# A change to a kernel

A Trainium2 kernel in Tile. Each change is traced through the code before it is run; then its result is given, and at the end why.

## The inputs

From the reference program:

~~~python
D_MODEL = 1024
BATCH = 1
SEQ = 512
DEPTH = 1
D_MIX = D_MODEL
D_S5 = D_MIX // 2
S5_GROUP = 16
N_S5_GROUPS = D_S5 // S5_GROUP
S5_STATE = 64
D_GDN = D_MIX - D_S5
GDN_HEAD_DIM = 128
N_GDN_HEADS = D_GDN // GDN_HEAD_DIM
CONV_WIDTH = 4
CHUNK = 64
D_IN = D_S5 + 4 * D_GDN + 2 * N_GDN_HEADS
N_EXPERT_GROUPS = 4
EXPERTS_PER_GROUP = 8
N_EXPERTS = N_EXPERT_GROUPS * EXPERTS_PER_GROUP
TOP_K_IN_GROUP = 2
D_EXPERT = D_MODEL // 4
N_MOD = 6
EPS = 1e-6
DEPTH_2 = 2
N_META = 16
BLOCK = 128
PAD = BLOCK - N_META
D_RNN = D_MODEL
LRU_BLOCKS = 8
LRU_BS = D_RNN // LRU_BLOCKS
LRU_C = 8.0
CONV_A = 4
N_Q_HEADS = 16
N_KV_HEADS = 2
HEAD_DIM = 64
Q_PER_KV = N_Q_HEADS // N_KV_HEADS
WINDOW = 128
Q_DIM = N_Q_HEADS * HEAD_DIM
KV_DIM = N_KV_HEADS * HEAD_DIM
EVEN_IN = 2 * D_RNN + Q_DIM + 2 * KV_DIM
EVEN_MIX = D_RNN + Q_DIM
D_SSM = 2 * D_MODEL
SSD_HEADDIM = 64
SSD_HEADS = D_SSM // SSD_HEADDIM
SSD_GROUPS = 8
SSD_HPG = SSD_HEADS // SSD_GROUPS
SSD_STATE = 128
CONV_C = 4
def setup_inputs(seed=0):
    out = dict(first_inputs(seed))
    for name, value in second_inputs(seed + 1).items():
        if name != "x":
            out[name + "_2"] = value
    return out
def setup_inputs(seed=0):
    import zlib
    import numpy as np
    out = dict(_drawn_inputs(seed))
    spreads = {}
    factors = {'norm1_g': 3.403,
     'lam_re': 64.0,
     'log_step': 101.464,
     's5_b_re': 158.568,
     's5_b_im': 150.832,
     's5_c_re': 167.456,
     's5_c_im': 157.536,
     'w_glu': 2.837,
     'b_glu': 64.0,
     'gdn_norm_g': 3.889,
     'l0_lru_b_a_2': 33.578,
     'l0_lru_b_x_2': 8.0,
     'l0_ffn_conv_b_2': 5.375,
     'l1_ssm_conv_b_2': 7.726,
     'l1_ffn_conv_b_2': 8.0,
     'norm2_g': 6.214,
     'lam_im': 35.304}
    for name, (base, spread) in spreads.items():
        noise = np.random.default_rng([zlib.crc32(name.encode()), seed]).standard_normal(out[name].shape)
        drawn = base * np.exp(spread * noise) if base else spread * noise
        out[name] = jnp.asarray(drawn.astype(out[name].dtype))
    for name, factor in factors.items():
        out[name] = (out[name] * factor).astype(out[name].dtype)
    return out
~~~

## The kernel

This version passes the check below. Parts that the changes do not touch are left out, as marked.

~~~python
from contextlib import ExitStack, contextmanager
import concourse.bass as bass
import concourse.tile as tile
from concourse import mybir
F32 = mybir.dt.float32
F32R = mybir.dt.float32r
BF16 = mybir.dt.bfloat16
I32 = mybir.dt.int32
U32 = mybir.dt.uint32
AF = mybir.ActivationFunctionType
ALU = mybir.AluOpType
AX = mybir.AxisListType
PSUM = bass.MemoryType.PSUM
DRAM = bass.MemoryType.DRAM
EPS = 1e-6
# ... lines 16 to 22 left out
class Stream:
    def __init__(self, kb, ra=4, sa=2):
        self.kb, self.ra, self.sa = kb, ra, sa
# ... lines 26 to 29 left out
    def plan(self, name, ap, split=True, width=128):
        self.units.append((name, ap, split, width))
# ... lines 32 to 41 left out
    def _split(self):
        i = self.ns
        name, ap, split, width = self.units[i]
        t, n = self.raw.pop(i)
# ... lines 46 to 56 left out
    def ensure(self, i):
        last = len(self.units) - 1
        while self.nd <= min(i + self.ra, last):
            self._load()
        if self.stop is not None:
            last = min(last, self.stop - 1)
        while self.ns <= min(i + self.sa, last):
            self._split()
    def take(self, name):
# ... lines 66 to 69 left out
        return self.parts.pop(i)
class PE:
    def __init__(self, tc):
        self.tc, self.fixed, self.last = tc, False, None
    def _add(self, ins):
        if self.fixed:
            if self.last is not None:
# ... lines 77 to 81 left out
    def fix(self, on):
        self.fixed, self.last = on, None
    def matmul(self, *a, **k):
        return self._add(self.tc.nc.tensor.matmul(*a, **k))
    def transpose(self, *a, **k):
        return self._add(self.tc.nc.tensor.transpose(*a, **k))
class KB:
# ... lines 89 to 113 left out
    def later(self, n):
        self.tc.cur_priority += n
        yield
        self.tc.cur_priority -= n
    def name(self, s):
        self.uid += 1
        return f"{s}_{self.uid}"
    def ps(self, tag="acc"):
        return self.pp.tile([128, self.nb, 512], F32, tag=tag, bufs=self.nps[tag], name=self.name("ps"))
    def aux(self):
        return self.ps("aux")
    def bank(self, tag):
        return self.pp.tile([128, 512], F32, tag=tag, bufs=self.nps[tag], name=self.name("pb"))
    def sb(self, shape, dt, tag, bufs):
        return self.sp.tile(shape, dt, tag=tag, bufs=bufs, name=self.name(tag))
    def phase(self, name):
        return self.tc.tile_pool(name=name, bufs=1, reuse_waits="tile")
    def x8(self, dt=F32):
        return self.sb([128, 8, T2], dt, "x8", 4)[:, :, :self.T]
    def row(self, pool, tag, bufs, dt=F32):
        return pool.tile([128, self.T], dt, tag=tag, bufs=bufs, name=self.name(tag))
    def consts(self, vecs, cst):
# ... lines 136 to 140 left out
        self.ident = self.C("ident")
# ... lines 142 to 155 left out
    def mm_step(self, ps, w, xh, xl, j, k, first, last):
# ... lines 157 to 159 left out
        for i, (t0, n) in enumerate(self.H):
            mm(ps[:m, i, :n], wh, xh(k)[:, t0:t0 + n], start=first, stop=False)
        for i, (t0, n) in enumerate(self.H):
            mm(ps[:m, i, :n], wh, xl(k)[:, t0:t0 + n], start=False, stop=False)
        for i, (t0, n) in enumerate(self.H):
            mm(ps[:m, i, :n], wl, xh(k)[:, t0:t0 + n], start=False, stop=last)
    def gemm(self, xh, xl, jobs, group=2, fine=False):
        i = 0
        while i < len(jobs):
            g = jobs[i:i + group]
            i += len(g)
            group_now = len(g)
            group = 1
            if group_now > 1:
                ws = [self.S.take(u[0][0]) for u, _ in g]
                pss = [self.ps() for _ in g]
                n = g[0][0][0][1]
                for k in range(n):
                    for w, ps in zip(ws, pss):
                        self.mm_step(ps, w, xh, xl, k, k, k == 0, k == n - 1)
                        if fine:
                            yield False
                for (u, evac), ps in zip(g, pss):
                    evac(ps)
                    yield True
            else:
                units, evac = g[0]
                ps = self.ps()
                tot = sum(n for _, n in units)
                k = 0
                for nm, n in units:
                    w = self.S.take(nm)
                    for j in range(n):
                        self.mm_step(ps, w, xh, xl, j, k, k == 0, k == tot - 1)
                        if fine:
                            yield False
                        k += 1
                evac(ps)
                yield True
    def square_into(self, acc, src, first, eng=None):
        nc = self.nc
        if first:
            nc.scalar.activation(acc, src, AF.Square)
            return
        t = self.sb([128, self.T], F32, "sq", 2)
        if len(acc.shape) == 3:
            t = self.hv(t)
# ... lines 207 to 212 stand in the diff
        if T % 128:
            starts.append(T - 128)
        m = len(starts)
        ps = self.aux()
        for c, s in enumerate(starts):
# ... lines 218 to 225 stand in the diff
        t = self.sb([128, 32], F32, "r1", 2)[:, :m]
        r = self.sb([128, 32], F32, "r2", 2)[:, :m]
        nc.gpsimd.tensor_tensor(r0, ms, self.C("mhalf")[:, :m], op=ALU.pow)
        nc.vector.tensor_tensor(t, r0, r0, op=ALU.mult)
        nc.vector.tensor_tensor(t, t, ms, op=ALU.mult)
        nc.vector.tensor_scalar(t, t, -0.5, 1.5, op0=ALU.mult, op1=ALU.add)
        nc.vector.tensor_tensor(r, r0, t, op=ALU.mult)
        return r
    def bcast(self, r, starts):
        nc = self.nc
        ps = self.aux()
        done = 0
        for c, s in enumerate(starts):
            e = s + 128
            while done < e:
                hi = done // self.H[0][1]
                off = done - hi * self.H[0][1]
                n = min(e - done, self.H[0][1] - off)
                self.pe.matmul(ps[:, hi, off:off + n], r[:, c:c + 1].to_broadcast([128, 128]),
                                 self.ident[:, done - s:done - s + n], start=True, stop=True)
                done += n
        return ps
    def residual(self, y, rps, h, gpre):
        nc = self.nc
        xh, xl = self.x8(F32R), self.x8(F32R)
        acc = self.sb([128, self.T], F32, "acc", 2)
# ... lines 252 to 262 left out
    def rstd_sb(self, acc, n):
        rp = self.rstd(acc, n)
        r = self.sb([128, self.T], F32, "rstd", 1)
        self.nc.scalar.activation(self.hv(r), self.pv(rp), AF.Copy)
# ... lines 267 to 281 left out
def ffn(kb, pool, lay, xh, xl, acc, state):
# ... lines 283 to 287 left out
    def conv_in(q, ps):
        x = kb.row(pool, "fx", 2)
        nc.vector.tensor_tensor(kb.hv(x), kb.pv(ps), kb.hv(box["r"]), op=ALU.mult)
        a = kb.row(pool, "fa", 3)
# ... lines 292 to 297 left out
        def f(ps):
            if "r" not in box:
                box["r"] = kb.rstd_sb(acc, D)
            a = conv_in(c, ps)
            nc.scalar.activation(a, a, AF.Gelu_apprx_tanh)
            gcur[c] = a
        return f
    def evac_u(c):
        def f(ps):
            a = conv_in(22 + c, ps)
            g = gcur.pop(c)
            nc.vector.tensor_tensor(a, a, g, op=ALU.mult)
            ah[c] = kb.row(pool, "ah", 12, F32R)
            al[c] = kb.row(pool, "al", 12, F32R)
            nc.scalar.activation(ah[c], a, AF.Copy)
            nc.vector.tensor_tensor(al[c], a, f32(ah[c]), op=ALU.subtract)
        return f
    def upjobs(cs):
        for c in cs:
            yield [(f"{lay}u{c}", 8)], evac_g(c)
            yield [(f"{lay}u{22 + c}", 8)], evac_u(c)
    yacc = kb.sb([128, T], F32, "acc", 2)
    kb.psum(3, 1)
    def evac_d(hf, m):
        def f(ps):
            y = box["y"]
            if hf == 0:
                nc.scalar.activation(kb.hv(y[:, m]), kb.pv(ps), AF.Copy)
                return
            nc.vector.tensor_tensor(kb.hv(y[:, m]), kb.pv(ps), kb.hv(y[:, m]), op=ALU.add)
            kb.square_into(yacc, y[:, m], m == 0)
            nc.scalar.activation(y[:, m], y[:, m], AF.Copy, scale=kb.V(f"{lay}_ffn_post_norm", m))
        return f
    X = (lambda k: xh[:, k], lambda k: xl[:, k])
    yield from kb.gemm(*X, list(upjobs(range(12))), group=2)
    y = box["y"] = kb.x8()
    state["y"] = lambda k: y[:, k]
    for hf in range(2):
        base = hf * 11
        jobs = [([(f"{lay}d{hf}{m}a", 6), (f"{lay}d{hf}{m}b", 5)], evac_d(hf, m)) for m in range(8)]
        yield from kb.gemm(lambda k: ah[base + k], lambda k: al[base + k], jobs, group=1)
        if hf == 0:
            yield from kb.gemm(*X, list(upjobs(range(12, 22))), group=1)
# ... lines 341 to 355 left out
    ts, tt, stt = kb.nc.vector.tensor_scalar, kb.nc.vector.tensor_tensor, kb.nc.vector.scalar_tensor_tensor
# ... lines 357 to 364 left out
        tt(out, out, r, op=ALU.mult)
# ... lines 366 to 369 left out
    tt(out, out, i.bitcast(F32), op=ALU.mult)
    ts(n, x, -87.3, None, op0=ALU.is_ge)
    tt(out, out, n, op=ALU.mult)
GELU_C = 0.7978845608028654
def gelu2(kb, out, x, t):
    nc = kb.nc
    nc.scalar.activation(t, x, AF.Square)
# ... lines 377 to 380 left out
def softplus(kb, out, x, t1, t2, t3):
    nc = kb.nc
    nc.scalar.activation(t1, x, AF.Abs)
    nc.scalar.activation(t1, t1, AF.Exp, scale=-1.0)
# ... lines 385 to 401 left out
def l0_mixer(kb, pool, xh, xl, acc, state):
# ... lines 403 to 405 left out
    X = (lambda k: xh[:, k], lambda k: xl[:, k])
    def lru(dt=F32):
        return kb.row(pool, "lru", 14, dt)
# ... lines 409 to 411 left out
    def load_wax(h):
        for w, n in enumerate(("l0_lru_w_a", "l0_lru_w_x")):
# ... lines 414 to 434 left out
    def evac_xr(j):
        def f(ps):
            if j % 4 == 0:
                load_wax(j // 4)
            x = kb.row(pool, "tx", 2)
            scaled(ps, x)
            c = kb.row(pool, "tc", 2)
            cw = lambda t: kb.V("l0_lru_conv_w", t * 8 + j)
            nc.scalar.activation(c, x, AF.Identity, bias=kb.V("l0_lru_conv_b", j), scale=cw(3))
            for s in (1, 2, 3):
                nc.vector.scalar_tensor_tensor(c[:, s:], x[:, :-s], cw(3 - s), c[:, s:], op0=ALU.mult, op1=ALU.add)
            if j % 2 == 0:
                R2[j // 2] = pt([128, 2, T], "S", 3)
            r = R2[j // 2][:, j % 2]
            mn = kb.row(pool, "tm", 1)
            U[j] = lru()
            for w, b in ((0, "l0_lru_b_a"), (1, "l0_lru_b_x")):
                for t0, n in kb.H:
                    p = kb.bank("g")[:, :n]
                    t = slice(t0, t0 + n)
                    nc.tensor.matmul(p, wax[w][:, 128 * (j % 4):128 * (j % 4) + 128], c[:, t], start=True, stop=True)
                    if w == 0:
                        nc.scalar.activation(mn[:, t], p, AF.Relu, bias=nb[:, j:j + 1], scale=-1.0)
                        nc.scalar.activation(r[:, t], p, AF.Abs, bias=kb.V(b, j))
                    else:
                        nc.scalar.activation(U[j][:, t], p, AF.Tanh, bias=hb[:, j:j + 1], scale=0.5)
            nc.scalar.activation(r, r, AF.Tanh, scale=0.5)
            nc.scalar.activation(mn, mn, AF.Exp, scale=-1.0)
            nc.vector.scalar_tensor_tensor(r, r, 1.0, mn, op0=ALU.add, op1=ALU.mult)
            nc.vector.scalar_tensor_tensor(U[j], U[j], 1.0, c, op0=ALU.add, op1=ALU.mult)
        return f
    def recurrence(js):
        A = {}
        R = R2[js[0] // 2]
        for j in js:
            A[j] = lru()
            r = R[:, j % 2]
            nc.scalar.activation(A[j], r, AF.Exp, scale=cneg(j))
            nc.scalar.activation(r, r, AF.Tanh, scale=cpos(j))
            q = kb.row(pool, "tm", 1)
            nc.scalar.activation(q, A[j], AF.Square)
# ... lines 476 to 480 left out
    khl = [pt([128, T], "khl", 2, F32R) for _ in range(2)]
# ... lines 482 to 487 left out
    def evac_k(ps):
        x = kb.row(pool, "tx", 2)
        scaled(ps, x)
        hilo(khl[0], khl[1], x)
    def evac_v(ps):
        scaled(ps, vf)
        p = kb.bank("g")
        nc.tensor.transpose(p[:16, :128], vf[:, 0:16], kb.ident)
        nc.scalar.activation(vmeta, p[:16, :128], AF.Copy)
    def evac_q(j):
        def f(ps):
            x = kb.row(pool, "tx", 2)
            scaled(ps, x)
            hilo(qh[:, j], ql[:, j], x)
        return f
    def heads3(dst, j, kv, t0, n, kk, N):
        r = slice(kv * 64, kv * 64 + 64)
        for i, (q, k) in enumerate(((qh, 0), (qh, 1), (ql, 0))):
# ... lines 506 to 509 left out
    def attention_meta():
        P = pt([128, 2, 16], "mP", 1)
        ps = [kb.bank("t") for _ in range(2)]
# ... lines 513 to 524 left out
        nc.vector.tensor_reduce(st[:, 0], P, axis=AX.X, op=ALU.max)
        nc.vector.tensor_tensor(st[:, 0], st[:, 0], s8, op=ALU.max)
        nc.vector.tensor_scalar(st[:, 1], st[:, 0], -0.125, None, op0=ALU.mult)
        for kv in range(2):
            nc.scalar.activation(P[:, kv], P[:, kv], AF.Exp, bias=st[:, 1, kv:kv + 1], scale=0.125,
                                 accum_out=st[:, 2, kv:kv + 1])
        nc.vector.tensor_tensor(s8, s8, st[:, 0], op=ALU.subtract)
        nc.scalar.activation(s8, s8, AF.Exp, scale=0.125)
# ... lines 533 to 535 left out
        ps = kb.bank("t").rearrange("p (a b) -> p a b", a=2)
        for kv in range(2):
            nc.vector.tensor_scalar(P[:, kv], P[:, kv], st[:, 3, kv:kv + 1], None, op0=ALU.mult)
            nc.tensor.transpose(ps[:16, kv, :128], P[:, kv], kb.ident)
# ... lines 540 to 547 left out
    def attention_block(i):
# ... lines 549 to 552 left out
        if lo > NMETA:
            kk = [pt([128, 256], "kcat", 2, F32R) for _ in range(2)]
# ... lines 555 to 563 left out
        ps = kb.bank("t")
        vh, vl = pt([128, 2, 128], "vh", 2, F32R), pt([128, 2, 128], "vl", 2, F32R)
        for c in ch:
            nc.tensor.transpose(ps[:kc[c], 128 * c:128 * c + 128], vv[:, 128 * c:128 * c + kc[c]], kb.ident)
# ... lines 568 to 571 left out
    def softmax(blk, kv, j0):
        t0, n, nk, kk, kc, ch, vh, vl, dist = blk
        S = pt([128, 4, 248], "S", 3)
# ... lines 575 to 584 left out
        nc.vector.tensor_reduce(m, S[:n, :, :nk], axis=AX.X, op=ALU.max)
# ... lines 586 to 588 left out
        for q in range(4):
            nc.scalar.activation(S[:n, q, :nk], S[:n, q, :nk], AF.Exp, bias=negm[:, q:q + 1], scale=0.125,
                                 accum_out=sm_[:, q:q + 1])
        nc.scalar.activation(es, es, AF.Exp, scale=0.125)
# ... lines 593 to 597 left out
    def values(blk, kv, j0, S):
        t0, n, nk, kk, kc, ch, vh, vl, dist = blk
        ph, pl = {}, {}
        for c in ch:
            ph[c], pl[c] = pt([128, 416], "ph", 3, F32R), pt([128, 416], "pl", 3, F32R)
            ps = kb.bank("t")
            for q in range(4):
                nc.tensor.transpose(ps[:kc[c], n * q:n * q + n], S[:n, q, 128 * c:128 * c + kc[c]], kb.ident[:n, :n])
# ... lines 606 to 608 left out
        for x, (v, p, c) in enumerate(terms):
# ... lines 610 to 614 left out
    def attention():
        todo = None
        for i in range(len(QB)):
            blk = attention_block(i)
            for kv in range(2):
                for j0 in (0, 4):
                    S = softmax(blk, kv, j0)
                    if todo:
                        values(*todo)
                    todo = (blk, kv, j0, S)
                    yield
        values(*todo)
        yield
    def evac_gate(j):
        def f(ps):
            x, q = kb.row(pool, "tx", 2), kb.row(pool, "tc", 2)
            scaled(ps, x)
            gelu2(kb, x, x, q)
            nc.vector.scalar_tensor_tensor(U[j], x, 0.5, U[j], op0=ALU.mult, op1=ALU.mult)
        return f
    kb.psum(2, 1, g=2)
    for j, _ in enumerate(kb.gemm(*X, [([(f"xr{j}", 8)], evac_xr(j)) for j in range(8)], group=2)):
        if j % 2 == 1:
            recurrence(range(j - 1, j + 1))
        yield
    yield from kb.gemm(*X, [([("k", 8)], evac_k), ([("v", 8)], evac_v)] +
                       [([(f"q{j}", 8)], evac_q(j)) for j in range(8)], group=1)
    kb.psum(2, 0, s=2, t=2)
    attention_meta()
    yacc = kb.sb([128, T], F32, "acc", 2)
    y = {}
    def evac_oa(m):
        def f(ps):
            y[m] = lru()
            nc.scalar.activation(kb.hv(y[m]), kb.pv(ps), AF.Copy)
        return f
    def evac_ob(m):
        def f(ps):
            nc.vector.tensor_tensor(kb.hv(y[m]), kb.pv(ps), kb.hv(y[m]), op=ALU.add)
            kb.square_into(yacc, y[m], m == 0)
            nc.scalar.activation(y[m], y[m], AF.Copy, scale=kb.V("l0_mix_post_norm", m))
        return f
    def rest():
        yield from kb.gemm(*X, [([(f"ga{j}", 8)], evac_gate(j)) for j in range(8)], group=1)
# ... lines 659 to 661 left out
        yield from kb.gemm(lambda k: yah[:, k], lambda k: yal[:, k],
                           [([(f"l0o0{m}", 8)], evac_oa(m)) for m in range(8)], group=1)
    fg = rest()
    for x, _ in enumerate(attention()):
        if x % 5 != 4:
            next(fg, None)
        yield
    yield from fg
    kb.psum(3, 1)
    yield from kb.gemm(lambda k: qh[:, k], lambda k: ql[:, k], [([(f"l0o1{m}", 8)], evac_ob(m)) for m in range(8)],
                       group=1)
# ... lines 673 to 688 left out
def l1_mixer(kb, pool, dram, xh, xl, acc, state):
    nc = kb.nc
    kb.psum(2, 1, s=2)
# ... lines 692 to 695 left out
    def row():
        return kb.row(pool, "row", 12)
    def scaled(ps, dst, m=128):
# ... lines 699 to 709 left out
    def evac_dt(ps):
        r = [row()[:32] for _ in range(6)]
# ... lines 712 to 716 left out
        nc.scalar.activation(na, kb.V("l1_a_log")[:32], AF.Exp)
        nc.vector.tensor_scalar(t1, sp, na, -1.0, op0=ALU.mult, op1=ALU.mult)
        for t0, n in CK:
            nc.vector.tensor_tensor_scan(cs[:, t0:t0 + n], kb.C("ones1")[:32].to_broadcast([32, n]), t1[:, t0:t0 + n],
                                         0.0, op0=ALU.mult, op1=ALU.add)
            nc.scalar.activation(t2[:, t0:t0 + n], cs[:, t0:t0 + n], AF.Exp, bias=cs[:, t0 + n - 1:t0 + n], scale=-1.0)
        nc.scalar.dma_start(cs_d, cs)
        nc.vector.tensor_tensor(t2, t2, sp, op=ALU.mult)
        nc.scalar.activation(t3, cs, AF.Exp)
# ... lines 726 to 728 left out
        for a, src in enumerate((sp, t2, cs)):
            for c, (t0, n) in enumerate(CK):
                nc.tensor.transpose(p4[:n, a, c], src[:, t0:t0 + n], kb.ident[:32, :32])
# ... lines 732 to 735 left out
    def evac_conv(key, q):
        def f(ps):
            x = kb.row(pool, "tx", 2)
            scaled(ps, x)
            c = row()
            cw = lambda t: kb.V("l1_ssm_conv_w", t * 32 + q)
            nc.scalar.activation(c, x, AF.Identity, bias=kb.V("l1_ssm_conv_b", q), scale=cw(3))
            for s in (1, 2, 3):
                nc.vector.scalar_tensor_tensor(c[:, s:], x[:, :-s], cw(3 - s), c[:, s:], op0=ALU.mult, op1=ALU.add)
            nc.scalar.activation(c, c, AF.Silu)
            R[key] = c
        return f
    def evac_z(q):
        def f(ps):
            c = row()
            scaled(ps, c)
            nc.scalar.activation(c, c, AF.Silu)
            R["z", q] = c
        return f
    def jobs():
        yield [("dt", 8)], evac_dt
        for g in range(8):
            yield [(f"B{g}", 8)], evac_conv(("B", g), 16 + g)
            yield [(f"C{g}", 8)], evac_conv(("C", g), 24 + g)
            for i in range(2):
                yield [(f"x{2 * g + i}", 8)], evac_conv(("x", 2 * g + i), 2 * g + i)
            for i in range(2):
                yield [(f"z{2 * g + i}", 8)], evac_z(2 * g + i)
    P = {}
    def prep(g):
        cd = pt([128, 4, 3], "cd", 2)
        P["cd", g] = cd
        for i in range(2):
# ... lines 769 to 776 left out
            for c, (t0, n) in enumerate(CK):
# ... lines 778 to 780 left out
            nc.scalar.activation(d[:, :, :L0], d[:, :, :L0], AF.Exp)
            nc.scalar.activation(d[:L1, :, L0:], d[:L1, :, L0:], AF.Exp)
            nc.scalar.activation(cd[:, 2 * i:2 * i + 2], bc[:, :, 227:428:100], AF.Exp)
            P["d", g, i] = d
    yh, yl = {}, {}
    Y = [kb.x8() for _ in range(2)]
    def ssd(g):
        B, C = R.pop(("B", g)), R.pop(("C", g))
        xs = [R.pop(("x", 2 * g + i)) for i in range(2)]
        ps = kb.bank("s").rearrange("p (c n) -> p c n", c=4)
        Bt = pt([128, 4, 128], "Bt", 1)
        for c in range(4):
            t0, n = CK[c]
            nc.tensor.transpose(ps[:n, c], B[:, t0:t0 + n], kb.ident)
        nc.scalar.activation(Bt[:, 0], ps[:, 0], AF.Copy)
        nc.scalar.activation(Bt[:L1, 1:], ps[:L1, 1:], AF.Copy)
        ps = kb.aux().rearrange("p a b -> p (a b)")[:, 84:84 + T]
# ... lines 798 to 808 left out
        for i in range(2):
            nc.tensor.transpose(p0[:, 128 * i:128 * i + 128], xs[i][:, :L0], kb.ident)
# ... lines 811 to 815 left out
        for i in range(2):
            p1 = kb.bank("s").rearrange("p (c n) -> p c n", c=4)
            for c in range(1, 5):
                t0, n = CK[c]
                nc.tensor.transpose(p1[:n, c - 1], xs[i][:, t0:t0 + n], kb.ident)
# ... lines 821 to 828 left out
        cd = P.pop(("cd", g))
        for c2 in range(2):
            ps = kb.bank("s")
            for c in (2 * c2, 2 * c2 + 1):
# ... lines 833 to 835 left out
                if c == 0:
                    nc.scalar.activation(pv[:, 0], st, AF.Copy)
                    continue
# ... lines 839 to 841 left out
        gacc = kb.sb([128, T], F32, "acc", 2)
        ys = []
        for i in range(2):
            d = P.pop(("d", g, i))
# ... lines 846 to 850 left out
            for c, (t0, n) in enumerate(CK):
# ... lines 852 to 859 left out
            t, e = kb.row(pool, "ty", 2), P.pop(("e", g, i))
            y = Y[g // 4][:, q % 8]
            ys.append(y)
# ... lines 863 to 865 left out
            nc.vector.tensor_tensor(y, y, R.pop(("z", q)), op=ALU.mult)
            kb.square_into(gacc, y, i == 0)
        rps = kb.rstd(gacc, 256)
        for y in ys:
            nc.vector.tensor_tensor(kb.hv(y), kb.hv(y), kb.pv(rps), op=ALU.mult)
    X = (lambda k: xh[:, k], lambda k: xl[:, k])
    for j, _ in enumerate(kb.gemm(*X, list(jobs()), group=2)):
# ... lines 873 to 876 left out
        yield
    yacc = kb.sb([128, T], F32, "acc", 2)
# ... lines 879 to 886 left out
    def evac_o(u, m):
        def f(ps):
            if u == 0:
                y[m] = row()
                nc.scalar.activation(kb.hv(y[m]), kb.pv(ps), AF.Copy)
                return
            nc.vector.tensor_tensor(kb.hv(y[m]), kb.pv(ps), kb.hv(y[m]), op=ALU.add)
            kb.square_into(yacc, y[m], m == 0)
            nc.scalar.activation(y[m], y[m], AF.Copy, scale=kb.V("l1_mix_post_norm", m))
        return f
    for u in range(2):
# ... lines 898 to 906 left out
        yield from kb.gemm(hi, lo, [([(f"l1o{u}{m}", 8)], evac_o(u, m)) for m in range(8)], group=1)
# ... lines 908 to 913 left out
class Ada:
    def __init__(self, kb, cs, mod):
        self.kb, self.cs, self.mod = kb, cs, mod
        self.ps = None
    def step(self, b, k):
        kb, nc = self.kb, self.kb.nc
        if k == 0:
            self.ps = kb.bank("ada")
        w = [kb.S.take(f"ada{b}{k}{hf}")[0] for hf in range(2)]
        for r in range(4):
            kb.pe.matmul(self.ps[32 * r:32 * r + 1], self.cs[:, k:k + 1],
                             w[r // 2][:, 512 * (r % 2):512 * (r % 2) + 512], start=k == 0, stop=k == 7)
        if k == 7:
            self.finish(b)
    def finish(self, b):
        kb, nc, ps = self.kb, self.kb.nc, self.ps
        rows = kb.sb([128, 512], F32, "acc", 2)
# ... lines 931 to 938 left out
        for i in range(4):
            kb.pe.transpose(pt[:, 128 * i:128 * i + 128], rows[:, 128 * i:128 * i + 128], kb.ident)
# ... lines 941 to 949 left out
class S5:
    def __init__(self, kb, pool, dram, big, tab):
        self.kb, self.pool, self.dram, self.nc = kb, pool, dram, kb.nc
# ... lines 953 to 959 left out
        tt = self.nc.vector.tensor_tensor
        tt(t[0], a[0], b[0], op=ALU.mult)
        tt(t[1], a[1], b[1], op=ALU.mult)
        tt(o[0], t[0], t[1], op=ALU.subtract)
        tt(t[0], a[0], b[1], op=ALU.mult)
        tt(t[1], a[1], b[0], op=ALU.mult)
        tt(o[1], t[0], t[1], op=ALU.add)
    def params(self):
        kb, nc, pt = self.kb, self.nc, self.pt
# ... lines 969 to 976 left out
        tt, ts, stt = nc.vector.tensor_tensor, nc.vector.tensor_scalar, nc.vector.scalar_tensor_tensor
        ei = pt([128, 32], "s5i", 1, I32)
        exp_small(kb, st, ls, t0, t1, ei)
        tt(ar, lr, st, op=ALU.mult)
        tt(ai, li, st, op=ALU.mult)
        exp_small(kb, mag, ar, t0, t1, ei)
        tt(rho, mag, mag, op=ALU.mult)
        tt(rho, rho, rho, op=ALU.mult)
        tt(rho, rho, rho, op=ALU.mult)
# ... lines 986 to 996 left out
        tt(t0, t0, t0, op=ALU.mult)
# ... lines 998 to 1009 left out
        tt(t0, lr, lr, op=ALU.mult)
        tt(t1, li, li, op=ALU.mult)
        tt(t0, t0, t1, op=ALU.add)
# ... lines 1013 to 1039 left out
        while k < 64:
# ... lines 1041 to 1061 left out
        tt(self.Dm, v[:, :, None].to_broadcast([16, 32, 16]),
           kb.ident[:16, None, :16].to_broadcast([16, 32, 16]), op=ALU.mult)
    def matrices(self, e):
        kb, nc, pt = self.kb, self.nc, self.pt
# ... lines 1066 to 1068 left out
        tt = nc.vector.tensor_tensor
# ... lines 1070 to 1080 left out
        ps = kb.bank("s").rearrange("p (g m) -> p g m", g=4)
        for i in range(4):
            nc.tensor.transpose(ps[:, i], BT[:, i].rearrange("p s h -> p (s h)"), kb.ident)
        B = pt([128, 4, 128], "s5B", 1)
        nc.scalar.activation(B, ps, AF.Copy)
        ps = kb.bank("s").rearrange("p (g m) -> p g m", g=4)
# ... lines 1087 to 1108 left out
        kb, nc, pt = self.kb, self.nc, self.pt
        B, G, T = M
        g = slice(4 * e, 4 * e + 4)
        tt = nc.vector.tensor_tensor
# ... lines 1113 to 1115 left out
        ps = kb.bank("s")
# ... lines 1117 to 1120 left out
        ps = kb.bank("s")
        nc.tensor.matmul(ps[:, :256], perm, V, start=True, stop=True)
        tt(v4(W), v4(ps[:, :256]), s, op=ALU.mult)
        tt(v4(V), v4(V), c, op=ALU.mult)
        tt(V, V, W, op=ALU.add)
# ... lines 1126 to 1129 left out
        ps = kb.bank("s")
# ... lines 1131 to 1134 left out
        tt(v4(V), v4(V), c, op=ALU.mult)
# ... lines 1136 to 1138 left out
        kb, nc, pt = self.kb, self.nc, self.pt
        B, G, T = M
        ps = kb.bank("s")
# ... lines 1142 to 1148 left out
    def row(self, q, r):
        nc, pt, kb = self.nc, self.pt, self.kb
        for e in (2 * q, 2 * q + 1):
            M = self.matrices(e)
            re = r[:, 4 * (e % 2):4 * (e % 2) + 4]
            self.outputs(q, e, re, self.states(e, re, M), M)
        y = self.Y[:, q].rearrange("p (t b) -> p t b", t=8)
        nc.scalar.dma_start(y, self.yd[q].rearrange("t h g b -> (h g) t b"))
        flat = self.Y[:, q]
        gelu2(kb, flat, flat, pt([128, 512], "s5g", 1))
        return flat
    def glu(self, ys):
        kb, nc, pt = self.kb, self.nc, self.pt
        z = kb.x8(F32R)
        zh, zl = ([z[:, 4 * i + q] for q in range(4)] for i in range(2))
        for q, y in enumerate(ys):
            nc.vector.tensor_scalar(y, y, 0.5, None, op0=ALU.mult)
            nc.scalar.activation(zh[q], y, AF.Copy)
            nc.vector.tensor_tensor(zl[q], y, f32(zh[q]), op=ALU.subtract)
        def evac(m):
            def f(ps):
                t = pt([128, 512], "s5g", 1)
                nc.scalar.activation(t, ps[:, 0], AF.Sigmoid, bias=kb.V("b_glu", m))
                nc.vector.tensor_tensor(t, ys[m], t, op=ALU.mult)
# ... lines 1173 to 1179 stand in the diff
        self.R = {}
    def pt(self, shape, tag, bufs, dt=F32):
        return self.pool.tile(shape, dt, tag=tag, bufs=bufs, name=self.kb.name(tag))
    def gates(self, ps):
        kb, nc, pt = self.kb, self.nc, self.pt
        tt = nc.vector.tensor_tensor
        ab = pt([128, 512], "gE", 1)[:36]
        nc.scalar.activation(ab, ps[:36, 0], AF.Copy)
        p = kb.bank("g")[:, :144].rearrange("p (c x) -> p c x", c=4)
        for c in range(4):
            kb.pe.transpose(p[:, c], ab[:, 128 * c:128 * c + 128], kb.ident[:36, :36])
        self.col = pt([128, 5, 4, 4], "gcol", 1)
        t = pt([128, 5, 4, 4], "gtmp", 1)
        x, sp, t1, t2, t3 = (t[:, i] for i in range(5))
        hb = lambda n: kb.V(n, 0, 4)[:, None].to_broadcast([128, 4, 4])
        tt(x, p[:, :, :4], hb("dt_bias"), op=ALU.add)
        nc.scalar.activation(t3, p[:, :, 32:36], AF.Tanh, scale=0.5)
        nc.vector.tensor_scalar(self.col[:, 1], t3, 0.5, 0.5, op0=ALU.mult, op1=ALU.add)
        softplus(kb, sp, x, t1, t2, t3)
        nc.scalar.activation(t1, hb("a_log"), AF.Exp)
        nc.vector.scalar_tensor_tensor(x, sp, -1.0, t1, op0=ALU.mult, op1=ALU.mult)
        p = kb.bank("g")[:, :32].rearrange("p (a c h) -> p a c h", a=2, c=4)
        flat = lambda ap: ap.rearrange("p c h -> p (c h)")
        kb.pe.matmul(flat(p[:, 0]), kb.C("tri"), flat(x), start=True, stop=True)
# ... lines 1204 to 1207 left out
        nc.scalar.activation(self.col[:, 2], t1, AF.Exp)
        nc.scalar.activation(self.col[:, 4], p[:, 1], AF.Exp)
        t = self.col[:, 3]
        nc.scalar.activation(t, g, AF.Exp)
        tt(t, t, self.col[:, 1], op=ALU.mult)
    def conv(self, key, q):
        kb, nc = self.kb, self.nc
        def f(ps):
            c = self.pt([128, 512], "gc", 4)
            p = ps[:, 0]
            cw = lambda t: kb.V("conv_w", t * 12 + q)
            with kb.tc.high_priority():
                nc.scalar.activation(c, p, AF.Copy, scale=cw(3))
                for s in (1, 2, 3):
                    nc.vector.scalar_tensor_tensor(c[:, s:], p[:, :-s], cw(3 - s), c[:, s:], op0=ALU.mult, op1=ALU.add)
            nc.scalar.activation(c, c, AF.Silu)
            self.R[key] = c
        return f
    def gate_z(self, h):
        def f(ps):
            z = self.pt([128, 512], "gz", 2)
            self.nc.scalar.activation(z, ps[:, 0], AF.Silu)
            self.R["z", h] = z
        return f
    def head(self, h):
        kb, nc, pt = self.kb, self.nc, self.pt
        tt = nc.vector.tensor_tensor
        c4 = lambda ap: ap.rearrange("p (c t) -> p c t", c=4)
        bank = lambda: c4(kb.bank("g"))
        row = lambda tag, bufs=1: c4(pt([128, 512], tag, bufs))
        cl = lambda i: self.col[:, i, :, h]
# ... lines 1239 to 1284 stand in the diff
            ps = bank()
            for c in range(4):
                if T is None:
                    kb.pe.transpose(ps[:, c], Lm[:, c], kb.ident)
                else:
                    kb.pe.matmul(ps[:, c], Lm[:, c], T[:, c], start=True, stop=True)
            W = row("gT", 2) if T is None else row("gW")
            tt(W, I4, ps, op=ALU.subtract)
# ... lines 1293 to 1299 stand in the diff
            if m < 128:
                p0 = bank()
                for c in range(4):
                    kb.pe.matmul(p0[:, c], TT[:, c], W[:, c], start=True, stop=True)
                T = row("gT", 2)
                nc.vector.tensor_copy(T, p0)
# ... lines 1306 to 1316 stand in the diff
            pv = kb.bank("g")[:, :256]
            kb.pe.matmul(pv[:, :128], TT[:, c], vb[:, c], start=True, stop=c == 0)
            if c:
# ... lines 1320 to 1325 stand in the diff
            if c < 3:
                kb.pe.matmul(pv[:, 128:], kt[:, c], vn, start=True, stop=True)
                S1 = pt([128, 128], "gS", 2)
                if c:
                    nc.vector.scalar_tensor_tensor(S1, S, cl(4)[:, c:c + 1], pv[:, 128:], op0=ALU.mult, op1=ALU.add)
                else:
                    nc.vector.tensor_copy(S1, pv[:, 128:])
                S = S1
            yield
        o = self.out(h)
# ... lines 1336 to 1342 stand in the diff
MIX1 = [("ab", 0)] + [(n, h) for h in range(4) for n in "kqvzu"]
def mix1_plan(S, a):
    w = a["w_in"]
    for k in range(8):
        ada_plan(S, a, 0, k)
    for j, (n, x) in enumerate(MIX1):
        if n == "ab":
            S.plan("ab", a["w_ab"], width=36)
        else:
            S.plan(f"{n}{x}", w[{"u": 0, "q": 4, "k": 8, "v": 12, "z": 16}[n] + x])
        if 3 <= j < 19:
            ada_plan(S, a, 1 + (j - 3) // 8, (j - 3) % 8)
    for m in range(4):
        S.plan(f"glu{m}", a["w_glu"][m])
    for m in range(8):
        S.plan(f"o1{m}", a["w_out"][m])
def mixer1(kb, pool, dram, mod, state):
    nc, a = kb.nc, kb.a
    kb.psum(2, 2, g=2, s=1, ada=1)
    def pt(shape, tag, bufs, dt=F32):
        return pool.tile(shape, dt, tag=tag, bufs=bufs, name=kb.name(tag))
    c1 = pt([128, C1W], "c1", 1)
    nc.scalar.dma_start(c1, a["c1"])
    kb.c1 = lambda n, i=0: c1[:, C1[n] + 128 * i:C1[n] + 128 * i + (1 if n == "sgn" else 128)]
# ... lines 1367 to 1372 left out
    for k in range(8):
        ada.step(0, k)
    acc = kb.sb([128, kb.T], F32, "acc", 2)
    for k in range(8):
        kb.square_into(acc, x[:, k], k == 0)
    rps = kb.rstd(acc, D)
# ... lines 1379 to 1383 left out
    for k in range(8):
        modulated(kb, x[:, k], k, s1[:, k:k + 1], mod[:, k:k + 1], xh, xl, x[:, k])
    X = (lambda k: xh[:, k], lambda k: xl[:, k])
    big = [kb.wp.tile([128, UNIT], F32, tag=t, bufs=kb.bw, name=kb.name("big")) for t in ("whi", "wlo")]
    with kb.later(3000):
        s5 = S5(kb, pool, dram, big, kb.sb([128, 8, T2], F32, "x8", 4))
    Y = s5.Y = state["Y"] = kb.x8()
    gdn = GDN(kb, pool, lambda h: Y[:, 4 + h])
    ys = {}
    def s5_row(h):
        def f(ps):
            r = s5.inputs(h, ps)
            with kb.later(3000):
                ys[h] = s5.row(h, r)
        return f
    def jobs():
        for n, h in MIX1:
            if n == "ab":
                f = gdn.gates
            elif n == "z":
                f = gdn.gate_z(h)
            elif n == "u":
                f = s5_row(h)
# ... lines 1407 to 1420 stand in the diff
    yh, yl = kb.x8(F32R), kb.x8(F32R)
    for k in range(8):
        nc.scalar.activation(yh[:, k], Y[:, k], AF.Copy)
        nc.vector.tensor_tensor(yl[:, k], Y[:, k], f32(yh[:, k]), op=ALU.subtract)
    state["hA"] = kb.sb([128, 8, T2], F32, "x8", 4)
    h = state["h"] = state["hA"][:, :, NMETA:]
    nc.scalar.dma_start(h, kb.a["x"])
    acc = state["acc"] = kb.sb([128, kb.T], F32, "acc", 2)
    def evac(m):
        def f(ps):
            nc.vector.scalar_tensor_tensor(h[:, m], ps[:, 0], mod[:, 16 + m:17 + m], h[:, m], op0=ALU.mult, op1=ALU.add)
            kb.square_into(acc, h[:, m], m == 0)
        return f
    yield from kb.gemm(lambda k: yh[:, k], lambda k: yl[:, k], [([(f"o1{m}", 8)], evac(m)) for m in range(8)], group=1)
NX = 4
def moe(kb, pool, mod, state):
    nc, a, tc = kb.nc, kb.a, kb.tc
    tt, ts, stt = nc.vector.tensor_tensor, nc.vector.tensor_scalar, nc.vector.scalar_tensor_tensor
    kb.psum(2, 2, g=1, u=2, t=1)
    def pt(shape, tag, bufs=1, dt=F32):
        return pool.tile(shape, dt, tag=tag, bufs=bufs, name=kb.name(tag))
    c2 = pt([128, C2W], "c2")
    nc.scalar.dma_start(c2, a["c2"])
# ... lines 1444 to 1449 left out
    def load(n):
        while pos[0] < min(n, len(order)):
# ... lines 1452 to 1456 left out
    h, acc = state["h"], state["acc"]
    rps = kb.rstd(acc, D)
# ... lines 1459 to 1467 left out
    mh, ml = (flat(kb.sb([128, 8, T2], F32R, "x8", 4)) for _ in range(2))
    for c in range(4):
        for hf in range(2):
            ps = kb.ps()[:, 0]
            for k in range(4):
                nc.tensor.transpose(ps[:, 128 * k:128 * k + 128], m[:, 4 * hf + k, 128 * c:128 * c + 128], kb.ident)
# ... lines 1474 to 1478 left out
    ps = kb.bank("g")[:, :144].rearrange("p (c e) -> p c e", c=4)
    for c in range(4):
        nc.tensor.transpose(ps[:, c], lr[:, 128 * c:128 * c + 128], kb.ident[:36, :36])
    lg = pt([128, 4, 36], "lg")
    nc.vector.tensor_copy(lg, ps)
    def first(o, x, top, rev, n):
# ... lines 1485 to 1487 left out
        nc.vector.tensor_reduce(t, o, axis=AX.X, op=ALU.max)
# ... lines 1489 to 1492 left out
    nc.vector.tensor_reduce(gm, gl, axis=AX.X, op=ALU.max)
    first(og, gl, gm, C("rev")[:, 4:], 4)
    tt(ge, gl, gm[:, :, None].to_broadcast([128, 4, 4]), op=ALU.subtract)
    nc.scalar.activation(ge, ge, AF.Exp)
    nc.vector.tensor_reduce(gs, ge, axis=AX.X, op=ALU.add)
    se = pt([128, 4, 4, 8], "se")
    tt(se, el, og[..., None].to_broadcast([128, 4, 4, 8]), op=ALU.mult)
    sel, o1, o2 = (pt([128, 4, 8], f"r8{i}") for i in range(3))
    nc.vector.tensor_reduce(sel, se.rearrange("p c g e -> p c e g"), axis=AX.X, op=ALU.add)
    nc.vector.tensor_reduce(v1, sel, axis=AX.X, op=ALU.max)
    first(o1, sel, v1, C("rev"), 8)
    stt(sel, o1, -1e30, sel, op0=ALU.mult, op1=ALU.add)
    nc.vector.tensor_reduce(v2, sel, axis=AX.X, op=ALU.max)
    first(o2, sel, v2, C("rev"), 8)
    tt(w1, v2, v1, op=ALU.subtract)
    nc.scalar.activation(w1, w1, AF.Exp)
    ts(t4, w1, 1.0, None, op0=ALU.add)
    tt(t4, t4, gs, op=ALU.mult)
    nc.vector.reciprocal(w0, t4)
    tt(w1, w1, w0, op=ALU.mult)
# ... lines 1513 to 1517 left out
    tt(Ob, OO[0], OO[1], op=ALU.add)
# ... lines 1519 to 1521 left out
    ps = kb.bank("g")[:, :160].rearrange("p (c e) -> p c e", c=5)
# ... lines 1523 to 1533 left out
    for i in range(2):
        tt(OO[i], OO[i], code, op=ALU.mult)
        nc.vector.tensor_reduce(sl[:, i], OO[i], axis=AX.X, op=ALU.add)
    rows = []
    for x, (src, tag) in enumerate(((sl[:, 0], "sq"), (sl[:, 1], "sq"), (w0, "acc"), (w1, "acc"))):
        rp = kb.bcast(src, [0, 128, 256, 384])
        r = kb.sb([128, 512], F32, tag, 2)
        nc.scalar.activation(r, rp[:, 0], AF.Copy)
        rows.append(r)
# ... lines 1543 to 1550 left out
    def gather(io, s, n):
# ... lines 1552 to 1556 left out
        out = [pt([128, 8, 128], "xs", 3) for _ in range(n // 128)]
        per = 512 // n
        for k0 in range(0, 8, per):
            ps = kb.bank("g").rearrange("p (k s) -> p k s", k=per)
            for k in range(per):
                f = slice(128 * (k0 + k), 128 * (k0 + k) + 128)
                for c in range(4):
                    for i, src in enumerate((mh, ml)):
                        nc.tensor.matmul(ps[:, k], src[:, c, f], P[:, c], start=c + i == 0, stop=c + i == 4)
            for i, o in enumerate(out):
                nc.scalar.activation(o[:, k0:k0 + per], ps[:, :, 128 * i:128 * i + 128], AF.Copy)
        return out
    def pair(xs, w, pc):
        ps = kb.bank("u")
# ... lines 1571 to 1586 left out
        for f in range(2):
            nc.tensor.transpose(p2[:, f], g[:, 128 * f:128 * f + 128], kb.ident)
# ... lines 1589 to 1601 left out
    def combine(parts, first):
        for f in range(8):
            ps = kb.aux()[:, 0]
            mm = [(y[:, 128 * f:128 * f + 128], PT) for yh, yl, PT in parts for y in (yh, yl)]
            for i, (y, PT) in enumerate(mm):
# ... lines 1607 to 1614 left out
    for p in range(16):
        j = p // 2
        w = []
        for e in (2 * p, 2 * p + 1):
            w.append([W.pop((e, u)) for u in range(6)])
        parts.append(pair(xs[j][p % 2], w, C("pcol")[:, p:p + 1]))
# ... lines 1621 to 1626 left out
        yield
    def items(cnt, wtag, bufs):
# ... lines 1629 to 1633 left out
        for x in range(2):
# ... lines 1635 to 1640 left out
            nc.vector.tensor_reduce(e, b, axis=AX.X, op=ALU.add)
            tt(b, b, cum, op=ALU.mult)
            nc.vector.tensor_reduce(pv, b, axis=AX.X, op=ALU.max)
# ... lines 1644 to 1665 left out
    for i in range(NX // 2):
        c = pt([128, 1], "cn", 2)
        nc.vector.memset(c, 2.0 * i)
        parts.append(items(c, "ew", ring))
# ... lines 1670 to 1674 left out
    nc.vector.tensor_reduce(nt, th, axis=AX.X, op=ALU.add)
    nc.vector.tensor_copy(ni, nt)
    yield
# ... lines 1678 to 1682 left out
def block1_end(kb, mod, state):
# ... lines 1684 to 1686 left out
    acc = kb.sb([128, kb.T], F32, "acc", 2)
# ... lines 1688 to 1690 left out
    rps = kb.rstd(acc, D)
# ... lines 1692 to 1696 left out
    acc = kb.sb([128, kb.T], F32, "acc", 2)
# ... lines 1698 to 1700 left out
def network(tc, a):
    with ExitStack() as ctx:
        kb = KB(tc, ctx, a)
        nc = kb.nc
        kb.consts(a["vec"], a["cst"])
        dram = ctx.enter_context(tc.tile_pool(name="dram", bufs=1, space=DRAM))
        mod = kb.cp.tile([128, 48], F32, name="mod")
        S = kb.S
# ... lines 1709 to 1715 left out
        def run(gen):
            for _ in gen:
                pass
# ... lines 1719 to 1726 left out
        xh, xl, acc = block1_end(kb, mod, st)
# ... lines 1728 to 1737 left out
        for lay in ("l0", "l1"):
            hd = spill(h, f"h_{lay}")
            with kb.phase(lay) as pool:
# ... lines 1741 to 1744 left out
                rps = kb.rstd(st["acc"], D)
# ... lines 1746 to 1749 left out
            rps = kb.rstd(st["acc"], D)
# ... lines 1751 to 1758 left out
def _vec_specs():
    s = []
    for l in ("l0", "l1"):
        for n in ("mix_pre_norm", "mix_post_norm", "ffn_pre_norm", "ffn_post_norm"):
            s.append((f"{l}_{n}", 8))
# ... lines 1764 to 1770 left out
def _layout():
# ... lines 1772 to 1777 left out
    for n, w in (("ident", 128), ("tri", 128), ("ones1", 1), ("mhalf", 32), ("mbias", 32), ("dist0", 120), ("dist1", 224),
# ... lines 1779 to 1801 left out
def pack(np, inp):
# ... lines 1803 to 1819 left out
    put("ident", np.eye(128, dtype=np.float32))
# ... lines 1821 to 1850 left out
    for i, m in enumerate(LV):
# ... lines 1852 to 1882 left out
    s5 = s5_order(np)
    d["w_in"] = wtiles(np, np.concatenate([wi[:, s5], wi[:, 512:2560]], 1))
# ... lines 1885 to 1887 left out
    d["w_glu"] = wtiles(np, g("w_glu")[s5][:, s5])
    d["w_out"] = wtiles(np, np.concatenate([g("w_out")[s5], g("w_out")[512:]], 0))
# ... lines 1890 to 1908 left out
def kernel(**inputs):
    import numpy as np
    import concourse.bacc as bacc
    from concourse.bass_utils import run_bass_kernel_spmd
# ... lines 1913 to 1924 left out
~~~

## The check

Each version is built for the chip and then run in the instruction-level simulator with its race detector on. The run must end, and the outputs must be finite and agree with the reference within bounds. A version can fail by a data race, a semaphore race, a deadlock, NaN or inf, wrong values, a read of memory that it has not written, or a refusal by the build. The simulator fills memory that was never written with NaN and refuses most reads of bytes that still belong to an earlier tile. Tile gives a tile its slot at its first write; tiles of one tag take their slots in the order in which the code first writes them, while other ready work may be reordered; a deadlock over slots is found when the kernel is built. The race detector takes semaphore waits and drains, with what follows from them, as order. Queue order serves between TensorE's matmuls and transposes, except in the row-tile case below; on another engine it does not order a compute instruction's write after an earlier compute instruction's read, whatever the distance. It also counts as data races, when nothing orders them, two engines on one PSUM bank and 32-partition quadrant, reads included; two matmuls from different row tiles of one tiling mode into one bank and quadrant; and two Pool instructions in which different Q7 cores both read or both write the same 16 partitions, the cores being counted from each operand's start partition. A wait on an engine's compute instruction covers its earlier compute instructions. Most reads of SBUF or PSUM bytes last written under another tensor's name are refused, padding included.

## Change 1, to the kernel above

~~~diff
--- before.py
+++ after.py
@@ -207,6 +207,8 @@
         nc.scalar.activation(t, src, AF.Square)
         (eng or nc.vector).tensor_tensor(acc, acc, t, op=ALU.add)
     def rstd(self, acc, n, eps=EPS):
+        return self.bcast(*self.rstd_cols(acc, n, eps))
+    def rstd_cols(self, acc, n, eps=EPS):
         nc = self.nc
         T = self.T
         starts = list(range(0, T - 127, 128))
@@ -218,8 +220,7 @@
             self.pe.matmul(ps[:, 0, c:c + 1], acc[:, s:s + 128], self.C("ones1"), start=True, stop=True)
         ms = self.sb([128, 8], F32, "ms", 2)
         nc.vector.tensor_scalar(ms[:, :m], ps[:, 0, :m], 1.0 / n, eps, op0=ALU.mult, op1=ALU.add)
-        r = self.rsqrt(ms[:, :m], m)
-        return self.bcast(r, starts)
+        return self.rsqrt(ms[:, :m], m), starts
     def rsqrt(self, ms, m):
         nc = self.nc
         r0 = self.sb([128, 32], F32, "r0", 2)[:, :m]
@@ -1173,7 +1174,8 @@
                 nc.scalar.activation(ys[m].rearrange("p (b t) -> p t b", t=8)[:, ::-1], t.rearrange("p (t b) -> p t b", t=8),
                                      AF.Copy)
             return f
-        yield from kb.gemm(lambda k: zh[k], lambda k: zl[k], [([(f"glu{m}", 4)], evac(m)) for m in range(4)], group=1)
+        yield from kb.gemm(lambda k: zh[k], lambda k: zl[k], [([(f"glu{m}", 4)], evac(m)) for m in range(4)], group=1,
+                           fine=True)
 class GDN:
     def __init__(self, kb, pool, out):
         self.kb, self.pool, self.nc, self.out = kb, pool, kb.nc, out
@@ -1239,46 +1241,61 @@
         colb = lambda i: self.col[:, i, :, h, None].to_broadcast([128, 4, 128])
         k, q, v, z = (self.R.pop((n, h)) for n in "kqvz")
         starts = [0, 128, 256, 384]
+        sq = {}
+        for n, x in (("k", k), ("q", q)):
+            sq[n] = kb.sb([128, 512], F32, "sq", 2)
+            nc.scalar.activation(sq[n], x, AF.Square)
+        rk = kb.rstd_cols(sq["k"], 1.0)
+        yield
         gb = c4(kb.bcast(cl(0), starts)[:, 0])
         E, Eb, eb = row("gE"), row("gEb"), row("geb")
         for c in range(4):
             nc.vector.tensor_scalar(E[:, c], gb[:, c], cl(0)[:, c:c + 1], 0.0, op0=ALU.subtract, op1=ALU.min)
+        nc.scalar.activation(E, E, AF.Exp)
         nc.scalar.activation(eb, gb, AF.Exp)
-        nc.scalar.activation(E, E, AF.Exp)
         tt(E, E, kb.C("tri")[:, None].to_broadcast([128, 4, 128]), op=ALU.mult)
+        yield
+        tt(k, k, kb.bcast(*rk)[:, 0], op=ALU.mult)
+        yield
+        rq = kb.rstd_cols(sq["q"], 1.0 / 128, 128 * EPS)
+        yield
         bb = c4(kb.bcast(cl(1), starts)[:, 0])
         tt(Eb, E, bb, op=ALU.mult)
-        for x, n, eps in ((k, 1.0, EPS), (q, 1.0 / 128, 128 * EPS)):
-            a = kb.sb([128, 512], F32, "sq", 2)
-            nc.scalar.activation(a, x, AF.Square)
-            rp = kb.rstd(a, n, eps)
-            tt(x, x, rp[:, 0], op=ALU.mult)
         k, q, v = c4(k), c4(q), c4(v)
+        yield
         ps = bank()
         for c in range(4):
             kb.pe.matmul(ps[:, c], k[:, c], k[:, c], start=True, stop=True)
         L = row("gL")
         tt(L, ps, Eb, op=ALU.mult)
-        ps = bank()
-        for c in range(4):
-            kb.pe.matmul(ps[:, c], k[:, c], q[:, c], start=True, stop=True)
-        QK = row("gQK")
-        tt(QK, ps, E, op=ALU.mult)
-        qd = row("gqd")
-        tt(qd, q, eb, op=ALU.mult)
-        ps = bank()
-        for c in range(4):
-            kb.pe.transpose(ps[:, c], v[:, c], kb.ident)
-        vb = row("gvb")
-        tt(vb, ps, colb(1), op=ALU.mult)
-        ps = bank()
-        for c in range(4):
-            kb.pe.transpose(ps[:, c], k[:, c], kb.ident)
-        kg, kt = row("gkg"), row("gkt")
-        tt(kg, ps, colb(3), op=ALU.mult)
-        tt(kt, ps, colb(2), op=ALU.mult)
+        yield
         I4 = kb.ident[:, None].to_broadcast([128, 4, 128])
         T = TT = None
+        todo = []
+        def f():
+            tt(q, q, c4(kb.bcast(*rq)[:, 0]), op=ALU.mult)
+        todo.append(f)
+        vb, kg, kt, QK, qd = (row(n) for n in ("gvb", "gkg", "gkt", "gQK", "gqd"))
+        def f():
+            ps = bank()
+            for c in range(4):
+                kb.pe.transpose(ps[:, c], v[:, c], kb.ident)
+            tt(vb, ps, colb(1), op=ALU.mult)
+        todo.append(f)
+        def f():
+            ps = bank()
+            for c in range(4):
+                kb.pe.transpose(ps[:, c], k[:, c], kb.ident)
+            tt(kg, ps, colb(3), op=ALU.mult)
+            tt(kt, ps, colb(2), op=ALU.mult)
+        todo.append(f)
+        def f():
+            ps = bank()
+            for c in range(4):
+                kb.pe.matmul(ps[:, c], k[:, c], q[:, c], start=True, stop=True)
+            tt(QK, ps, E, op=ALU.mult)
+            nc.gpsimd.tensor_tensor(qd, q, eb, op=ALU.mult)
+        todo.append(f)
         for lv, m in enumerate(LV):
             Lm = row("gLm", 2)
             tt(Lm, L, kb.c1("lm", lv)[:, None].to_broadcast([128, 4, 128]), op=ALU.mult)
@@ -1293,7 +1310,9 @@
             if T is None:
                 T, TT = W, row("gTT", 2)
                 tt(TT, I4, Lm, op=ALU.subtract)
+                yield
                 continue
+            yield
             p1 = bank()
             for c in range(4):
                 kb.pe.matmul(p1[:, c], W[:, c], TT[:, c], start=True, stop=True)
@@ -1306,11 +1325,15 @@
             TT = row("gTT", 2)
             nc.scalar.activation(TT, p1, AF.Copy)
             yield
+            if todo:
+                todo.pop(0)()
+                yield
         ps = bank()
         for c in range(4):
             kb.pe.matmul(ps[:, c], kg[:, c], TT[:, c], start=True, stop=True)
         kc = row("gkc")
         nc.scalar.activation(kc, ps, AF.Copy, scale=-1.0)
+        yield
         S = None
         po = bank()
         for c in range(4):
@@ -1320,6 +1343,7 @@
                 kb.pe.matmul(pv[:, :128], kc[:, c], S, start=False, stop=True)
             vn = pt([128, 128], "gvn", 2)
             nc.scalar.activation(vn, pv[:, :128], AF.Copy)
+            yield
             kb.pe.matmul(po[:, c], vn, QK[:, c], start=True, stop=c == 0)
             if c:
                 kb.pe.matmul(po[:, c], S, qd[:, c], start=False, stop=True)
@@ -1336,7 +1360,9 @@
         nc.scalar.activation(c4(o), po, AF.Copy)
         a = kb.sb([128, 512], F32, "sq", 2)
         nc.scalar.activation(a, o, AF.Square)
-        rp = kb.rstd(a, 128)
+        r = kb.rstd_cols(a, 128)
+        yield
+        rp = kb.bcast(*r)
         nc.vector.scalar_tensor_tensor(o, o, kb.V("gdn_norm_g"), rp[:, 0], op0=ALU.mult, op1=ALU.mult)
         tt(o, o, z, op=ALU.mult)
         yield
@@ -1407,14 +1433,30 @@
             else:
                 f = gdn.conv((n, h), {"q": 0, "k": 4, "v": 8}[n] + h)
             yield [(n if n == "ab" else f"{n}{h}", 8)], f
-    for j, _ in enumerate(kb.gemm(*X, list(jobs()), group=2)):
+    heads = []
+    def step():
+        while heads:
+            if next(heads[0], True) is None:
+                return True
+            heads.pop(0)
+        return False
+    j = 0
+    kb.pe.fix(True)
+    for done in kb.gemm(*X, list(jobs()), group=2, fine=True):
+        if not done:
+            step()
+            continue
         if MIX1[j][0] == "z":
-            for _ in gdn.head(MIX1[j][1]):
-                pass
+            heads.append(gdn.head(MIX1[j][1]))
         if 3 <= j < 19:
             ada.step(1 + (j - 3) // 8, (j - 3) % 8)
-        yield
-    yield from s5.glu([ys[q] for q in range(4)])
+        j += 1
+    for done in s5.glu([ys[q] for q in range(4)]):
+        step()
+    while step():
+        pass
+    kb.pe.fix(False)
+    yield
 def out1(kb, mod, state):
     nc = kb.nc
     Y = state["Y"]
~~~

### Trace

1. Hunks, in order.
- `rstd` splits into `rstd_cols` (column statistics, tags `aux`, `ms`, `r0`..`r2`, returns `r, starts`) and `bcast`.
- `S5.glu` calls `gemm` with `fine=True`.
- `head` start: two `sq` tiles; k and q scaling separated; yields; Exp on `E` moved ahead of `eb`.
- `head` middle: four closures in `todo` for q scaling, `vb`, `kg`/`kt`, `QK`/`qd`; `qd` moves from VectorE to Pool.
- Level loop: extra yields and one `todo.pop(0)()` per later level.
- Tail: yields after `kc`, `vn` and the output statistics.
- `mixer1`: `heads` list, `step()`, `kb.pe.fix(True/False)`, fine gemm, heads interleaved with projections and glu, one yield at the end.

2. Is `rstd` unchanged for its other callers? `return self.bcast(*self.rstd_cols(acc, n, eps))` passes `(r, starts)` into `bcast(self, r, starts)`. At T=512, `starts` is 0,128,256,384 and m=4. Same arithmetic, same order.

3. Control flow of `step()`. A head yields None, so `next(heads[0], True) is None` returns True. At exhaustion the default True is not None, so the head is popped and the loop goes on. `gemm` yields False per `mm_step` and True after each `evac`. `j` advances only on True, so `MIX1[j]` still matches the finished job. The first group holds `ab` and `k0`, giving 16 False and then two True; no head exists yet.

4. Runs of one head, counted by yields. Start: rk 1, E 2, k scaled 3, rq 4, Eb 5, L 6. The level masks are left out, but `I4 - Lm` is an exact inverse only for blocks of two, and `if m < 128` marks the last level. Doubling gives 2..128, seven levels. Level 0 yields once (7). Levels 1 to 4 yield three times each: 8-10, 11-13, 14-16, 17-19. Levels 5 and 6 yield twice: 20-23. `kc` is 24, the four chunks reach 32, the tail 33 and 34.

5. Does `todo` drain before its products are read? q scaling falls in run 10, `vb` in 13, `kg`/`kt` in 16, `QK`/`qd` in 19. `kg` is first read after the level loop (run 24), `vb` in the chunk loop, `QK` and `qd` after it. Six levels pass the pop and four items exist. q is scaled in run 10 and read in run 19, so `QK` and `qd` see the scaled q. The closures look up q at call time, after `k, q, v = c4(k), c4(q), c4(v)`, so the shapes are [128,4,128] on both sides. Rebinding the name `f` leaves the appended functions intact.

6. Tag `gc`, 4 slots: can the next head's conv tiles want slots that a suspended head still needs, with PE order fixed? Head 0 is appended when z0 ends. u0 gives runs 1-8, k1 runs 9-16, q1 runs 17-24. k1's evac takes the fourth slot after run 16. q1's evac comes after run 24, and the last readers of k0 and q0 are in run 19, of v0 in run 13. The readers stand earlier in code, so no slot waits on a later instruction. From z0 to z1 there are 40 runs against the 35 that a head needs; heads 0 to 2 end before the next starts. `gz` (2 slots) and the single-buffer tags `gE`, `gvb`, `gkc` therefore see one head at a time.

7. Head 3 begins at z3 and gets 8 runs during u3, then 16 False and 4 True from glu, 28 in all. `while step(): pass` carries it to its end before `yh, yl` are taken, so `Y[:, 7]` is written before it is read there.

8. Small tags held over yields. `sq`: the k and q tiles fill both slots; the next `sq` is `a` at the tail, after q's statistics in run 4. `r2`: rk is held from run 1 to 3 and rq from 4 to 10, and no other `rsqrt` is printed between. `aux` tiles open and close inside one run: `rstd_cols` copies its columns to `ms`, and each `bcast` result is consumed in its run.

9. PSUM `g`, 2 banks. Level tiles `ps`, then `p1` and `p0`, are all read before the run ends. In the chunk loop `pv` crosses the new yield while `po` is or becomes open: exactly two banks. Could Ada's finish need a third? It falls at j=10, when the head is at run 8, and at j=18, when head 2 is at run 32: `pv` of chunk 3 is read and only `po` is open. Whichever tag its `pt` uses (left out), one `g` bank is free.

10. Accumulation across the new yields. `po[:, c]` starts with `start=True` and the S term follows without it, with gemm matmuls between. The Trainium skill says `first_mm` clears bits only in the matmul's own bank and quadrants; the gemm writes an `acc` bank, so `po`'s bits stand. Between the two halves of one `po` chunk no other start hits that bank, since `kb.pe.matmul(po...)` calls sit in the same run. `pv[:, :128]` is complete and copied to `vn` before `pv[:, 128:]` starts in that bank.

11. Does the fixed PE order close a cycle? It chains matmuls in code order; from steps 6 to 9, every printed slot predecessor has its last reader earlier in code. S5's printed direct `nc.tensor` calls bypass the chain, so glu's chained matmuls can wait for `zh` while S5 rows proceed; nothing printed in S5 reads a head's result. The body of `_add` is left out.

12. `nc.gpsimd.tensor_tensor(qd, q, eb, ...)`: q, eb and qd are fp32 SBUF tiles from partition 0, so no PSUM operand, and each core keeps its own partitions, as in the `pow` call. Tile adds the waits from VectorE's q, from ScalarE's `eb`, and to the matmul reading `qd`.

13. `x8` order: z in glu follows the last u3 matmul on xh/xl, then yh, yl, hA, as before. glu touches Y rows 0-3 while head 3 writes row 7: disjoint. Weight takes keep the plan's order, since `ada.step` still follows its job and the glu units come last.

14. `E` is exponentiated before `eb`, but `eb` reads `gb`, not `E`; values are the same.

15. Weighing: no fault was found. The riskiest point is slot order under the fixed PE chain, chiefly `gc`, closed by the `todo` pops that end reads of k, q and v by run 19, ahead of q1's write after run 24. A residual doubt is the unseen `_add` and level list. A pass is expected.

Verdict before the run: it passes the check (chance of passing: 84 in 100).

### Result

The version passed the check.

## Why change 1 passed

A near version read memory that it had not written, or went out of bounds:

~~~text
RuntimeError: Attempt to read data for sbuf tensor x8_35_554 (id: 62) accessed memory that's potentially conflicting with
  - x8_3_89 (line 128, 
~~~

From that version to this one:

~~~diff
--- before.py
+++ after.py
@@ -1435,14 +1435,15 @@
             yield [(n if n == "ab" else f"{n}{h}", 8)], f
     heads = []
-    def chain():
-        for g in heads:
-            yield from g
-    chain = chain()
+    def step():
+        while heads:
+            if next(heads[0], True) is None:
+                return True
+            heads.pop(0)
+        return False
     j = 0
     kb.pe.fix(True)
     for done in kb.gemm(*X, list(jobs()), group=2, fine=True):
         if not done:
-            if heads:
-                next(chain, None)
+            step()
             continue
         if MIX1[j][0] == "z":
@@ -1452,6 +1453,6 @@
         j += 1
     for done in s5.glu([ys[q] for q in range(4)]):
-        next(chain, None)
-    for _ in chain:
+        step()
+    while step():
         pass
     kb.pe.fix(False)
~~~

The exposed place is the hand-over between heads. Head 0 takes 34 yields, so its generator ends on the 35th call, while 40 False steps (u0, k1, q1, v1, z1 at 8 each) pass before head 1 is appended. `step()` survives this: `next(heads[0], True)` gives True at the end, `heads.pop(0)` removes the head, and an empty list only returns False; a later append is picked up afresh.

In the near version, `for g in heads: yield from g` meets the end of a one-item list on that 35th call, so the generator `chain` finishes. A finished Python generator never resumes, so `next(chain, None)` and `for _ in chain` do nothing afterwards and heads 1 to 3 emit no instructions. `Y[:, 5]` to `Y[:, 7]`, their output through `lambda h: Y[:, 4 + h]`, stay unwritten, yet `nc.scalar.activation(yh[:, k], Y[:, k], AF.Copy)` reads all eight rows. The message refuses a read of `x8_35_554` over bytes still belonging to `x8_3_89`; that the first is `Y` and the reader this copy is likely, since the message does not name them so. The deciding rule comes from the code (generator behaviour); the message shows its effect.

On a chip. No chip run of this version is shown, and a pass in the simulator leaves that open.

The trace in hindsight. The forecast was right. Step 3 decided it: "the head is popped and the loop goes on", with step 6's 40 runs against 35 and step 7's drain before `yh`. The recount agrees: 6 + 1 + 12 + 4 + 1 + 8 + 2 = 34 yields. The trace did not single this hand-over out; step 15 called the `gc` slot order the riskiest place. One clause is false: step 10 puts "gemm matmuls between" the `start=True` matmul of `po[:, c]` and its S term, but no yield stands between those two calls, as the same step says further on; its conclusion holds. Step 4's seven levels rest on the left-out `LV`, step 9 on Ada's left-out `pt`, and step 11 on the unseen body of `_add`. The pass settles for this build that no slot deadlock or race turned up.

To carry over. When work is turned into generators stepped from a list that grows later, count whether the list can run empty between appends, and check that the driver can resume then; a finished generator silently drops every later item, leaving its outputs unwritten.
